# A change to a kernel

A Trainium2 kernel in raw Bass. Each change is traced through the code before it is run; then its result is given, and at the end why.

## The inputs

From the reference program:

~~~python
D_MODEL = 1024
BATCH = 1
SEQ = 1024
DEPTH = 1
ROPE_THETA = 500000.0
NORM_EPS = 1e-6
NEG_BIG = -1e30
MLA_HEADS = 8
MLA_NOPE_DIM = 64
MLA_ROPE_DIM = 32
MLA_V_DIM = 64
MLA_Q_RANK = 384
MLA_KV_RANK = 256
MLA_WIDTH = MLA_HEADS * MLA_V_DIM
Q_BLOCK = 128
DIL_HEADS = 8
DIL_HEAD_DIM = 64
DIL_WIDTH = DIL_HEADS * DIL_HEAD_DIM
DIL_ROT_DIM = DIL_HEAD_DIM // 4
DIL_BRANCHES = ((128, 1), (512, 4), (2048, 16))
MIX_WIDTH = MLA_WIDTH + DIL_WIDTH
IN_COLS = MLA_Q_RANK + MLA_KV_RANK + MLA_ROPE_DIM + 3 * DIL_WIDTH
N_EXPERTS = 16
EXPERT_FF = 1024
EC_CAPACITY_FACTOR = 2
N_MOD = 6
DEPTH_2 = 2
CTX_LEN = 256
GRID_W = 64
HEAD_DIM = 64
MIX_W = D_MODEL
A_HEADS = D_MODEL // (4 * HEAD_DIM)
A_DK = HEAD_DIM // 2
A_DV = HEAD_DIM
A_W = A_HEADS * HEAD_DIM
B_HEADS = 3 * D_MODEL // (8 * HEAD_DIM)
B_KV_HEADS = 2
B_W = B_HEADS * HEAD_DIM
B_KV_W = B_KV_HEADS * HEAD_DIM
C_HEADS = 3 * D_MODEL // (8 * HEAD_DIM)
C_W = C_HEADS * HEAD_DIM
WIN_H = 8
WIN_W = 16
EPS = 1e-6
def setup_inputs(seed=0):
    out = dict(first_inputs(seed))
    for name, value in second_inputs(seed + 1).items():
        if name != "x":
            out[name + "_2"] = value
    return out
def setup_inputs(seed=0):
    import zlib
    import numpy as np
    out = dict(_drawn_inputs(seed))
    spreads = {}
    factors = {'b_ada': 4.596,
     'g_mix': 8.0,
     'g_q': 8.0,
     'w_uq': 3.533,
     'g_kv': 8.0,
     'g_ffn': 5.449,
     'b_router': 8.0,
     'ctx_2': 3.383,
     'norm_g_2': 7.988,
     'b_ada_2': 8.0,
     'diff_q_norm_2': 8.0,
     'diff_k_norm_2': 8.0,
     'lambda_q1_2': 8.0,
     'lambda_k1_2': 8.0,
     'lambda_q2_2': 8.0,
     'lambda_k2_2': 8.0,
     'diff_subln_2': 8.0,
     'gqa_q_norm_2': 8.0,
     'gqa_k_norm_2': 8.0,
     'nat_q_norm_2': 8.0,
     'nat_k_norm_2': 8.0,
     'nat_rpb_2': 8.0}
    for name, (base, spread) in spreads.items():
        noise = np.random.default_rng([zlib.crc32(name.encode()), seed]).standard_normal(out[name].shape)
        drawn = base * np.exp(spread * noise) if base else spread * noise
        out[name] = jnp.asarray(drawn.astype(out[name].dtype))
    for name, factor in factors.items():
        out[name] = (out[name] * factor).astype(out[name].dtype)
    return out
~~~

## The kernel

This version passes the check below. Parts that the changes do not touch are left out, as marked.

~~~python
import itertools
import math
from contextlib import ExitStack
import concourse.bass as bass
import numpy as np
from concourse import mybir
F32 = mybir.dt.float32
F32R = mybir.dt.float32r
I32 = mybir.dt.int32
U32 = mybir.dt.uint32
ALU = mybir.AluOpType
ACT = mybir.ActivationFunctionType
AX = mybir.AxisListType
P = 128
D = 1024
KC = D // P
S = 1024
ST = S // P
CTX = 256
# ... lines 20 to 40 left out
GRID = 64
ROWS = S // GRID
# ... lines 43 to 50 left out
TC = P // ROWS
# ... lines 52 to 56 left out
def shape_constants():
# ... lines 58 to 61 left out
    row, col = (t % ROWS).astype(f), (t // ROWS).astype(f)
# ... lines 63 to 74 left out
    ci, r = np.arange(P)[:, None, None] // ROWS, np.arange(P)[:, None, None] % ROWS
    cj, kr = np.arange(3 * TC)[None, :, None], np.arange(ROWS)[None, None, :]
    r0 = np.clip(r - WH // 2, 0, ROWS - WH)
# ... lines 78 to 82 left out
def bias_layout(rpb):
    ci, r = np.arange(P)[:, None, None] // ROWS, np.arange(P)[:, None, None] % ROWS
    cj, kr = np.arange(3 * TC)[None, :, None], np.arange(ROWS)[None, None, :]
# ... lines 86 to 92 left out
def _build(nc, a, k, out, ctx):
# ... lines 94 to 96 left out
    def sem(name):
        sems.append(nc.alloc_semaphore(name))
        return sems[-1]
# ... lines 100 to 103 left out
    def keep(name, shape, dt=F32):
        return ctx.enter_context(nc.sbuf_tensor(name, shape, dt))
# ... lines 106 to 126 left out
    x_sb, x_part = twins(ctx, "x_sb", [P, ST * D])
# ... lines 128 to 136 left out
    h2_d = dram("h2_d", (S, D))
# ... lines 138 to 141 left out
    x_d, ctx_d = dram("x_d", (S, D)), dram("ctx_d", (CTX, D))
# ... lines 143 to 153 left out
    def mod_bias(first, count):
        for row, c0, c1 in [(a["b_ada"], 0, MOD1 // MN)] + [
                (a["b_ada_2"][l:l + 1, :], (MOD1 + l * MOD2) // MN, (MOD1 + (l + 1) * MOD2) // MN) for l in range(L2)]:
            lo, hi = max(c0, first), min(c1, first + count)
            if lo < hi:
                yield lo - first, hi - lo, row[:, (lo - c0) * MN:(hi - c0) * MN]
# ... lines 160 to 185 left out
    def stage_modulation():
# ... lines 187 to 192 left out
        with nc.sbuf_tensor("mod_cin", [P, KC, 3], F32) as c_in, \
# ... lines 194 to 220 left out
            def _(act):
                act.wait_ge(zeros, 1)
                mod_load_bias(act, b_sb, chunks[0], n, biases)
                act.dma_start(x_sb[:, :].rearrange("p (t d) -> p t d", d=D),
# ... lines 225 to 230 left out
                for t in range(ST):
                    scalar.activation(sqr[:, :], x_sb[:, t * D:(t + 1) * D], ACT.Square, accum_out=squares[:, t:t + 1])
# ... lines 233 to 261 left out
    def stage_norm(name, sources, g_row, hT, copies=(), ahead=None):
        kept = sem(f"{name}_kept")
        load, gcol, sq_in, sq_out = sem(f"{name}_ld"), sem(f"{name}_g"), sem(f"{name}_var"), sem(f"{name}_root")
        xn_full = sem(f"{name}_xn")
        t_full, a_free, v_free = sem(f"{name}_t"), sem(f"{name}_afree"), sem(f"{name}_vfree")
        n_src = len(sources)
        with nc.sbuf_tensor(f"{name}_cols", [P, 3 * n_src, KC], F32) as cols, \
# ... lines 269 to 275 left out
            def _(sp):
# ... lines 277 to 283 left out
                for dst, src in copies:
                    sp.dma_start(dst.rearrange("(t p) d -> p t d", p=P), src[:, :].rearrange("p (t d) -> p t d", d=D))\
                        .then_inc(kept, 16)
                sp.wait_ge(load, 48 * n_src)
                if copies:
                    sp.wait_ge(kept, 16 * len(copies))
            @block.scalar
            def _(act):
# ... lines 292 to 295 left out
                for i, (_, tiles, *_) in enumerate(sources):
                    if i == 0:
                        act.wait_ge(gcol, 1)
                    for t in range(tiles):
                        act.wait_ge(t_full, at + 1)
                        for c in range(KC // 2, KC):
                            scalar.activation(hT[:, c, at * P:(at + 1) * P], ps[:, at % 2, c, :], ACT.Identity,
# ... lines 303 to 306 left out
            def _(dve):
# ... lines 308 to 315 left out
                def scaled(at):
                    i, src, t = tiles_of[at]
                    if at >= 2:
                        dve.wait_ge(t_full, at - 1)
                    vector.tensor_scalar(xn[:, at % 2, :], src[:, t * D:(t + 1) * D], r[:, at:at + 1], None, ALU.mult)
                    dve.drain().then_inc(xn_full, 1)
                def modulated(at):
                    i = tiles_of[at][0]
                    dve.wait_ge(t_full, at + 1)
                    for c in range(KC // 2):
                        vector.tensor_scalar(hT[:, c, at * P:(at + 1) * P], ps[:, at % 2, c, :],
# ... lines 327 to 335 left out
            def _(pe):
                for at in range(total):
# ... lines 338 to 343 left out
                    mm.then_inc(t_full, 1)
# ... lines 345 to 352 left out
    def stage_product(name, hT, hT_part, nt, w, N, dst, ring):
# ... lines 354 to 359 left out
        store = [sem(f"{name}_st{j}") for j in range(2)]
        half = nt // 2
        wv = w.rearrange("(k p) n -> p k n", p=P)
        dv = dst.rearrange("(t p) n -> p t n", p=P)
        with ExitStack() as st_:
# ... lines 365 to 393 left out
            def _(act):
                def features(t):
                    tok = slice(t * P, (t + 1) * P)
                    scalar.activation(hH[:, :, tok].bitcast(F32R), hT[:, :, tok], ACT.Copy)
                    act.drain().then_inc(h_high, 1)
                def weights_high(n, i):
                    c0, c1 = pieces[i]
                    if i == 0:
                        act.wait_ge(w_in[n % 2], 16 * (n // 2 + 1))
                    scalar.activation(wH[:, n % 2, c0:c1, :].bitcast(F32R), w_sb[:, n % 2, c0:c1, :], ACT.Copy)
# ... lines 404 to 419 left out
            def _(dve):
                for t in range(nt):
                    tok = slice(t * P, (t + 1) * P)
                    dve.wait_ge(h_high, t + 1)
                    vector.tensor_tensor(hT_part[:, :, tok].bitcast(F32R), hT[:, :, tok], hH[:, :, tok], ALU.subtract)
                    dve.drain().then_inc(h_low, 1)
                    if t == 0:
                        for i, (c0, c1) in enumerate(pieces):
                            dve.wait_ge(w_high, i + 1)
                            vector.tensor_tensor(w_part[:, 0, c0:c1, :].bitcast(F32R), w_sb[:, 0, c0:c1, :],
                                                 wH[:, 0, c0:c1, :], ALU.subtract)
# ... lines 431 to 439 left out
            def _(pool):
                for n in range(tiles):
                    if n + 1 < tiles:
                        for i, (c0, c1) in enumerate(pieces):
                            w_ = (slice(None), (n + 1) % 2, slice(c0, c1), slice(None))
                            pool.wait_ge(w_high, (n + 1) * NP_ + i + 1)
                            pool.tensor_tensor(w_part[w_].bitcast(F32R), w_sb[w_], wH[w_], ALU.subtract).then_inc(w_low, 1)
                    pool.wait_ge(act_out, (n + 1) * half)
                    pool.wait_ge(dve_out, (n + 1) * half)
# ... lines 449 to 502 left out
    def stage_heads1():
# ... lines 504 to 516 left out
        with ExitStack() as st_:
            sb = lambda nm, shape: st_.enter_context(nc.sbuf_tensor(f"{n}_{nm}", shape, F32))
# ... lines 519 to 565 left out
            def _(dve):
                h = ROPE // 2
                def tables(t):
                    return [rot1[:, t, m:m + 1, c0:c1] for c0, c1 in ((0, 16), (16, NF)) for m in range(2)]
# ... lines 570 to 590 left out
                def heads(t):
# ... lines 592 to 596 left out
                    for b in range(2):
# ... lines 598 to 600 left out
                        for m, (half, w) in enumerate(((0, cosm), (1, sinm), (0, sinm), (1, cosm))):
                            vector.tensor_tensor(tmp[m][:, hs, :], qv[:, :, NOPE + half * h:NOPE + (half + 1) * h],
# ... lines 603 to 621 left out
            def _(act):
# ... lines 623 to 649 left out
                def finished(t):
                    if t >= 2:
                        act.wait_ge(t_st[t % 2], 128 * (t // 2))
                    for u, (m, c0, c1) in enumerate(UNITS):
                        act.wait_ge(tr, t * NU + (u + 1))
                        scale = (qscale, 1.0, 64 ** -0.5, 1.0)[m]
                        scalar.activation(outT[m][:, t % 2, LOW, c0:c1, :], tps[:, u % 2, 0:c1 - c0, :], ACT.Copy, scale=scale)
# ... lines 657 to 674 left out
            def _(pe):
# ... lines 676 to 680 left out
                def finished(t):
# ... lines 682 to 686 left out
                    for u, (m, c0, c1) in enumerate(UNITS):
                        if t * NU + u >= 2:
                            pe.wait_ge(ev, t * NU + u - 1)
                        for c in range(c0, c1):
                            mm = tensor.transpose(tps[:, u % 2, c - c0, :], srcs[m][:, c * P:(c + 1) * P], ident[:, :])
# ... lines 692 to 716 left out
            @block.gpsimd
            def _(pool):
                for t in range(ST):
                    for m in range(4):
                        pool.wait_ge(high, t * 4 + m + 1)
                        o = outT[m][:, t % 2]
                        pool.tensor_tensor(o[:, LOW].bitcast(F32R), o[:, LOW], o[:, HIGH], ALU.subtract).then_inc(low, 1)
    def stage_attention(name, loops, pp, addr, dq, sk, tiles, add_bias=None, extra=None,
                        aside=None, prepare=None, apart=False):
        nq, nt_k, dv = len(tiles), sk // P, 64
        steps = [(p, t, j) for p in range(pp) for t in range(nq) for j in range(2)]
        n, M = len(steps), len(steps) // 2
        RING = 4
        ld = [sem(f"{name}_ld{b}") for b in range(2)]
        ex0, tr0 = sem(f"{name}_ex0"), sem(f"{name}_tr0")
        sc, mx, ex, tr, eva, evd, pv, oc, ft, od = (
            sem(f"{name}_{s}") for s in ("sc", "mx", "ex", "tr", "eva", "evd", "pv", "oc", "ft", "od"))
        st = [sem(f"{name}_st{b}") for b in range(2)]
        stored = [sem(f"{name}_ok{b}") for b in range(2)]
        pv_credit = nq + 1
        wide = dq > 64
        stack = {32: [((HIGH, LOW, HIGH, LOW), (HIGH, HIGH, LOW, LOW))] * 2,
                 64: [((HIGH, LOW), (HIGH, HIGH))] * 2}.get(dq)
        count = [sum(b - a_ for a_, b in r) for r in tiles]
        spans = [[(0, r[0][1] - r[0][0]), (512, 512 + r[1][1] - r[1][0])] if apart and len(r) == 2 else
                 [(0, min(w, 512)), (512, w)] if w > 512 else [(0, w)] for r, w in zip(tiles, count)]
        widest = max(s[-1][1] for s in spans)
# ... lines 744 to 753 stand in the diff
        def parts_before(g):
            return sum(by_dve(t) is not None for _, t, _ in steps[:g])
        def starts(t):
            return (0, 512) if apart else itertools.accumulate([0] + [b - a_ for a_, b in tiles[t][:-1]])
        def pieces(t):
            for at, (a_, b) in zip(starts(t), tiles[t]):
                while a_ < b:
                    m = min(b - a_, 512 - at % 512)
                    yield at, a_, m
                    at, a_ = at + m, a_ + m
        def chunks(t):
            return [(at + i * P, c) for at, (a_, b) in zip(starts(t), tiles[t]) for i, c in enumerate(range(a_ // P, b // P))]
        def operands(b, q_, k_):
            if wide:
                for x in (HIGH, LOW):
                    yield qT[0:dq, x, b], q_[x]
                    for j in range(2):
                        yield kT[0:dq, x, b, j], k_[x][j]
                return
            for j in range(2):
                for m, (qx, kx) in enumerate(zip(*stack[j])):
                    rows = slice(m * dq, (m + 1) * dq)
                    yield qT[rows, 0, b, j], q_[qx][:, j, :]
                    yield kT[rows, 0, b, j], k_[kx][j]
                if dq == 64:
                    for m in range(2):
# ... lines 780 to 795 left out
        with ExitStack() as st_:
            sb = lambda nm, shape: st_.enter_context(nc.sbuf_tensor(f"{name}_{nm}", shape, F32))
# ... lines 798 to 801 left out
            prob, pT = sb("prob", [P, SB, widest]), sb("pT", [P, 2, 2, widest])
            nm = sb("nm", [P, SB])
            den, rd = sb("den", [P, RING, 2, 2]), sb("rd", [P, 2])
            oT, o = sb("oT", [P, P]), sb("o", [P, 2, nq, 2 * dv])
            ps = [st_.enter_context(nc.psum_tensor(f"{name}_ps{b}", [P, banks * 512], F32)) for b in range(SB)]
# ... lines 807 to 810 left out
            if extra is not None:
                extra_ready = sem(f"{name}_extra")
            if aside is not None:
                aside_done = sem(f"{name}_aside")
            @block.sync
            def _(sp):
                if extra is not None:
                    extra(sp, extra_ready)
                def body(it):
                    for p in range(pp):
                        b = p % 2
                        q_, k_, v_, _ = addr(it, p)
                        sp.wait_ge(pv, it * M + (p * nq + 1))
                        for dst, src in operands(b, q_, k_):
                            sp.dma_start(dst, src).then_inc(ld[b], 16)
                        for m, vj in enumerate(v_):
                            sp.dma_start(v[:, b, :, m * dv:(m + 1) * dv], vj.rearrange("(t p) d -> p t d", p=P)).then_inc(ld[b], 16)
                iterate(sp, body)
                if aside is not None:
                    sp.wait_ge(aside_done, 16 * aside(sp, aside_done))
            @block.tensor
            def _(pe):
                credit(pe, pv, pv_credit)
                def body(it):
                    def scores(h):
                        p, t, j = steps[h]
                        if t == 0 and j == 0:
# ... lines 838 to 845 stand in the diff
                                                   start=i == 0, stop=i == len(ab) - 1)
                        mm.then_inc(sc, 1)
                    def transposes(h):
# ... lines 849 to 855 stand in the diff
                                mm.then_inc(tr0, 1)
                        if by_dve(t):
                            mm.then_inc(tr, 1)
                    def values(m, second):
                        p, t, _ = steps[2 * m]
                        ch = chunks(t)
                        half = -(-len(ch) // 2)
                        if not second:
                            pe.wait_ge(eva, it * n + (2 * m + 2))
                            pe.wait_ge(evd, it * n + (2 * m + 2))
                        for c in range(half, len(ch)) if second else range(half):
                            for j in range(2):
                                at, key = ch[c]
                                mm = tensor.matmul(po[j * dv:(j + 1) * dv, 0:P], v[:, p % 2, key, j * dv:(j + 1) * dv],
                                                   pT[:, m % 2, j, at:at + P], start=c == 0, stop=c == len(ch) - 1)
                        if second:
                            mm.then_inc(pv, 1)
                    def turned(m):
                        pe.wait_ge(oc, it * M + (m + 1))
                        if m:
                            pe.wait_ge(od, it * M + m)
                        tensor.transpose(pf[:, 0:P], oT[:, :], ident[:, :]).then_inc(ft, 1)
                    for h in range(n + 4 + LAG):
                        g = h - LAG
                        if h < n:
                            scores(h)
                        if 0 <= g < n:
                            transposes(g)
                        if g % 2 == 0 and g >= 4:
                            turned((g - 4) // 2)
                        if g % 2 == 0 and 2 <= g < n + 2:
                            values((g - 2) // 2, False)
                        if g % 2 and 3 <= g < n + 3:
                            values((g - 3) // 2, True)
                iterate(pe, body)
            @block.vector
            def _(dve):
                if extra is not None:
                    dve.wait_ge(extra_ready, 16)
                if prepare is not None:
                    prepare(dve)
                def body(it):
                    def turned_part(g):
                        if 0 <= g < n:
                            p, t, j = steps[g]
                            if by_dve(t):
                                dve.wait_ge(tr, it * parts_before(n) + parts_before(g + 1))
                                cols = slice(*by_dve(t))
                                vector.tensor_copy(pT[:, g // 2 % 2, j, cols], ps[g % SB][:, cols])
                                dve.drain()
                            credit(dve, evd, 1)
                    for h in range(n + 4 + LAG):
                        g = h - LAG
# ... lines 909 to 915 stand in the diff
                            dve.drain()
                            if t == 0:
                                dve.wait_ge(stored[p % 2], turn(it, p))
                            dve.wait_ge(ft, it * M + (m + 1))
                            for j in range(2):
                                s = slice(j * dv, (j + 1) * dv)
                                vector.tensor_scalar(o[:, p % 2, t, s], pf[:, s], rd[:, j:j + 1], None, ALU.mult)
                            dve.drain().then_inc(od, 1)
                        if h < n:
                            p, t, j = steps[h]
                            dve.wait_ge(sc, it * n + (h + 1))
                            most = nm[:, h % SB:h % SB + 1]
                            if add_bias is not None:
                                pause(dve, ticks)
                                add_bias(dve, ps[h % SB], most, p, j, t)
                            else:
                                vector.tensor_reduce(most, ps[h % SB][:, 0:count[t]], AX.X, ALU.max, negate=True)
                            dve.drain().then_inc(mx, 1)
                        turned_part(g)
                iterate(dve, body)
            @block.scalar
            def _(act):
                def body(it):
                    for h in range(n + 3 + LAG):
                        g = h - LAG
                        if g % 2 == 0 and g >= 4:
                            m = (g - 4) // 2
                            act.wait_ge(pv, it * M + (m + 1 + pv_credit))
                            if m:
                                act.wait_ge(ft, it * M + m)
                            scalar.activation(oT[:, :], po[:, 0:P], ACT.Copy)
                            act.drain().then_inc(oc, 1)
                        if 0 <= g < n:
                            p, t, j = steps[g]
                            act.wait_ge(tr0, it * n + (g + 1))
                            cols = slice(*by_act(t))
                            scalar.activation(pT[:, g // 2 % 2, j, cols], ps[g % SB][:, cols], ACT.Copy)
                            act.drain().then_inc(eva, 1)
                        if h < n:
                            p, t, j = steps[h]
                            m = h // 2
                            act.wait_ge(mx, it * n + (h + 1))
# ... lines 958 to 965 stand in the diff
                                                      accum_out=den[:, m % RING, x, j:j + 1])
                                act.drain().then_inc((ex0, ex)[x], 1)
                iterate(act, body)
            @block.gpsimd
            def _(pool):
                for b in range(2):
                    credit(pool, stored[b], 1)
                def body(it):
                    for p in range(pp):
                        b = p % 2
                        pool.wait_ge(od, it * M + (p + 1) * nq)
                        pool.dma_start(addr(it, p)[3].rearrange("(t p) d -> p t d", p=P), o[:, b]).then_inc(st[b], 16)
                        pool.wait_ge(st[b], turn(it, p) * 16)
                        credit(pool, stored[b], 1)
                iterate(pool, body)
    def stage_out(name, w_sb, w_part, nt, load_tile, make_y, gates, targets, n_loads, setup=None, n_setup=0,
                  setup_dve=None, setup_act=None, on_act=None, bufs=None, store=None, squared=False):
        gl, y_full, t_full, y_high, y_low, w_high, w_low, mm_done, out_done = (
            sem(f"{name}_{s}") for s in ("gl", "y", "t", "yhigh", "ylow", "whigh", "wlow", "mm", "out"))
        tl = [sem(f"{name}_in{j}") for j in range(2)]
        summed, stored = sem(f"{name}_summed"), sem(f"{name}_stored")
        with ExitStack() as st_:
            sb = lambda nm, shape: st_.enter_context(nc.sbuf_tensor(f"{name}_{nm}", shape, F32))
            g_sb = sb("g", [P, len(targets), D])
            yT, tmp = sb("yT", [P, 2, 2, KC, P]), sb("tmp", [P, D])
            wH = sb("wH", [P, KC, D])
            env = bufs(sb) if bufs else None
# ... lines 993 to 1000 left out
            def _(sp):
# ... lines 1002 to 1006 left out
                for t in range(1, nt):
                    if t >= 2:
                        sp.wait_ge(t_full, t - 1)
# ... lines 1010 to 1012 left out
            def _(pe):
                def transposes(t):
# ... lines 1015 to 1019 left out
                    mm.then_inc(t_full, 1)
# ... lines 1021 to 1038 left out
            def _(act):
                def weights_high(c0, c1):
                    for c in range(c0, c1):
# ... lines 1042 to 1046 left out
                for t in range(nt + 3):
                    if t < nt:
                        if on_act:
                            on_act(act, t, tl[t % 2], env)
                        act.wait_ge(t_full, t + 1)
# ... lines 1052 to 1064 left out
            def _(dve):
                def weights_low(c0, c1):
                    for c in range(c0, c1):
# ... lines 1068 to 1076 left out
                        dve.wait_ge(tl[t % 2], (t // 2 + 1) * 16 * n_loads)
                        if make_y:
                            make_y(dve, t, y_sb, env)
                            dve.drain()
                        credit(dve, y_full, 1)
                    if 1 <= t <= nt:
                        dve.wait_ge(y_high, t)
                        vector.tensor_tensor(yT[:, (t - 1) % 2, LOW].bitcast(F32R), tp[:, :, :], yT[:, (t - 1) % 2, HIGH],
                                             ALU.subtract)
                        dve.drain().then_inc(y_low, 1)
                    if t == 1:
                        weights_low(W0, KC)
                    if t >= 2:
                        m, x_, at = where[t - 2]
                        dve.wait_ge(mm_done, t - 1)
                        vector.tensor_tensor(tmp[:, :], ps[:, t % 2, :], g_sb[:, m, :], ALU.mult)
                        dve.drain().then_inc(out_done, 1)
                        xt = x_[:, at * D:(at + 1) * D]
                        vector.tensor_tensor(xt, xt, tmp[:, :], ALU.add)
                        dve.drain().then_inc(summed, 1)
            if store:
                @block.gpsimd
                def _(pool):
                    for t in range(nt):
                        pool.wait_ge(summed, t + 1)
                        store(pool, t, stored)
                    pool.wait_ge(stored, 16 * TC * nt)
    def stage_router(affT):
        n = "rt"
        ld, var, root, gd, kept = (sem(f"{n}_{s}") for s in ("ld", "var", "root", "gd", "kept"))
        h_full, t_full, hT_full, lg, soft, ex, at_full, at_out, st, soft_out = (
            sem(f"{n}_{s}") for s in ("h", "t", "hT", "lg", "max", "ex", "aT", "aTo", "st", "so"))
        chunks = MOD_ROUTER
        NM = len(chunks)
        mod_w = [sem(f"{n}_mw{j}") for j in range(MW)]
        mod_ps, mod_rows, mod_zero, mod_b, mod_out = (sem(f"{n}_{s}") for s in ("mps", "mrows", "mzero", "mb", "mout"))
        n_bias = 4 * len(list(mod_bias(chunks[0], NM)))
        with ExitStack() as st_:
            sb = lambda nm, shape: st_.enter_context(nc.sbuf_tensor(f"{n}_{nm}", shape, F32))
            mw_sb, mrow, mb_sb = sb("mw", [P, MW, KC, MN]), sb("mrow", [P, NM, MC4]), sb("mb", [P, NM, MC4])
            gb, scb, shb = sb("g", [P, D]), sb("sc", [P, D]), sb("sh", [P, D])
            wr, br = sb("wr", [P, KC, E]), sb("br", [P, E])
            ss = squares[:, 0:ST]
            rt, r, tm = (sb(x, [P, ST]) for x in ("rt", "r", "tm"))
            h2 = sb("h2", [P, 2, D])
            hT = sb("hT", [P, KC, P])
            lgt, aff = sb("lgt", [P, E]), sb("aff", [P, E])
            nm, den, rd = sb("nm", [P, 1]), sb("den", [P, 1]), sb("rd", [P, 1])
            tp = st_.enter_context(nc.psum_tensor(n + "_tp", [P, KC, P], F32))
            mp = st_.enter_context(nc.psum_tensor(n + "_mp", [P, MW, 512], F32))
            lp = st_.enter_context(nc.psum_tensor(n + "_lp", [P, 512], F32))
            ap_ = st_.enter_context(nc.psum_tensor(n + "_ap", [P, 2, 512], F32))
            block = st_.enter_context(nc.Block())
            @block.sync
            def _(sp):
                sp.dma_start(gb[:, :], over_partitions(a["g_ffn"], D)).then_inc(ld, 16)
                sp.dma_start(scb[:, :], over_partitions(mod_d[0:1, 4 * D:5 * D], D)).then_inc(ld, 16)
                sp.dma_start(shb[:, :], over_partitions(mod_d[0:1, 3 * D:4 * D], D)).then_inc(ld, 16)
                sp.dma_start(wr[:, :, :], a["w_router"][0].rearrange("(k p) e -> p k e", p=P)).then_inc(ld, 16)
                sp.dma_start(br[:, :], over_partitions(a["b_router"], E)).then_inc(ld, 16)
                for i, t in enumerate(chunks):
                    if i >= MW:
                        sp.wait_ge(mod_ps, i - MW + 1)
                    sp.dma_start(mw_sb[:, i % MW], mod_weights(t)).then_inc(mod_w[i % MW], 16)
                    if i == 0:
                        sp.wait_ge(mod_zero, 1)
                        mod_load_bias(sp, mb_sb, chunks[0], NM, mod_b)
                sp.wait_ge(ld, 80)
                sp.wait_ge(mod_rows, NM)
                mod_store(sp, mrow, chunks[0], NM, mod_out)
                sp.wait_ge(mod_out, 16 * 4)
            @block.scalar
            def _(act):
                act.wait_ge(var, 1)
                scalar.activation(rt[:, :], ss, ACT.Sqrt)
                act.drain().then_inc(root, 1)
                for t in range(ST):
                    act.wait_ge(t_full, t + 1)
                    if t:
# ... lines 1156 to 1166 stand in the diff
                rstd(dve, var, root, ss, rt[:, :], r[:, :], tm[:, :], 1)
                vector.memset(mb_sb[:, :, :], 0.0)
                dve.drain().then_inc(mod_zero, 1)
                dve.wait_ge(ld, 80)
                vector.scalar_tensor_tensor(gb[:, :], scb[:, :], 1.0, gb[:, :], ALU.add, ALU.mult)
                dve.drain().then_inc(gd, 1)
                def features(t):
                    b = t % 2
                    if t >= 2:
                        dve.wait_ge(st, 16 * (t - 1))
                    vector.scalar_tensor_tensor(h2[:, b, :], x_sb[:, t * D:(t + 1) * D], r[:, t:t + 1], gb[:, :],
                                                ALU.mult, ALU.mult)
                    dve.drain()
                    vector.tensor_tensor(h2[:, b, :], h2[:, b, :], shb[:, :], ALU.add)
                    dve.drain().then_inc(h_full, 1)
                features(0)
                dve.wait_ge(mod_b, 16 * n_bias)
                for t in range(ST):
                    if t + 1 < ST:
                        features(t + 1)
                    dve.wait_ge(lg, t + 1)
                    vector.tensor_tensor(lgt[:, :], lp[:, 0:E], br[:, :], ALU.add)
                    dve.drain()
                    vector.tensor_reduce(nm[:, :], lgt[:, :], AX.X, ALU.max, negate=True)
                    dve.drain().then_inc(soft, 1)
                    dve.wait_ge(ex, t + 1)
                    vector.reciprocal(rd[:, :], den[:, :])
                    dve.drain()
                    vector.tensor_scalar(aff[:, :], aff[:, :], rd[:, 0:1], None, ALU.mult)
                    dve.drain().then_inc(soft_out, 1)
                    mod_sum(dve, t, mrow, mb_sb, mp, mod_ps, mod_rows)
                    dve.wait_ge(at_full, t + 1)
                    vector.tensor_copy(affT[:, t * P:(t + 1) * P], ap_[0:E, t % 2, 0:P])
                dve.drain().then_inc(at_out, 1)
            @block.tensor
            def _(pe):
                def turned(t):
                    pe.wait_ge(h_full, t + 1)
                    if t:
                        pe.wait_ge(hT_full, t)
                    for c in range(KC):
                        mm = tensor.transpose(tp[:, c, :], h2[:, t % 2, c * P:(c + 1) * P], ident[:, :])
                    mm.then_inc(t_full, 1)
                pe.wait_ge(ld, 80)
                turned(0)
                for t in range(ST):
                    pe.wait_ge(hT_full, t + 1)
                    if t:
                        pe.wait_ge(soft, t)
                    for c in range(KC):
                        mm = tensor.matmul(lp[:, 0:E], hT[:, c, :], wr[:, c, :], start=c == 0, stop=c == KC - 1)
                    mm.then_inc(lg, 1)
                    if t + 1 < ST:
                        turned(t + 1)
                    mod_product(pe, t, mw_sb, mp, mod_w, mod_rows, mod_ps)
                    pe.wait_ge(soft_out, t + 1)
                    tensor.transpose(ap_[0:E, t % 2, 0:P], aff[:, :], ident[:, :]).then_inc(at_full, 1)
# ... lines 1224 to 1236 stand in the diff
        order = [(GATE, 0), (UP, 0)]
        for e in range(1, E):
            order += [(GATE, e), (UP, e), (DOWN, e - 1)]
        order += [(DOWN, E - 1)]
        return [(m, e, s_) for m, e in order for s_ in range(4)]
    def expert_rows(m, e, s_):
        return (a["w_gate"][0], a["w_up"][0], a["w_down"][0])[m][e, s_ * 2 * P:(s_ + 1) * 2 * P, :]\
            .rearrange("(k p) n -> p k n", p=P)
    def stage_choose(affT, gate_c, idx_c, to_c, ring, wl):
        chunks = MOD_CHOICE
        NM = len(chunks)
        mod_w = [sem(f"ch_mw{j}") for j in range(MW)]
        mod_ps, mod_rows, mod_zero, mod_b, mod_out = (sem(f"ch_{s}") for s in ("mps", "mrows", "mzero", "mb", "mout"))
        n_bias = 4 * len(list(mod_bias(chunks[0], NM)))
        found, tp_full = sem("ch_found"), sem("ch_t")
        with nc.sbuf_tensor("ch_vals", [E, CAP], F32) as vals, nc.sbuf_tensor("ch_idx", [E, CAP], U32) as idx, \
                nc.sbuf_tensor("ch_idxf", [E, CAP], F32) as idxf, \
                nc.sbuf_tensor("ch_row", [E, CAP], U32) as row, nc.sbuf_tensor("ch_col", [E, CAP], U32) as col, \
                nc.sbuf_tensor("ch_rowf", [E, CAP], F32) as rowf, nc.sbuf_tensor("ch_colf", [E, CAP], F32) as colf, \
                nc.sbuf_tensor("ch_mw", [P, MW, KC, MN], F32) as mw_sb, \
                nc.sbuf_tensor("ch_mrow", [P, NM, MC4], F32) as mrow, nc.sbuf_tensor("ch_mb", [P, NM, MC4], F32) as mb_sb, \
                nc.psum_tensor("ch_mp", [P, MW, 512], F32) as mp, \
                nc.psum_tensor("ch_ps", [P, 3, 512], F32) as ps, nc.Block() as block:
            @block.sync
            def _(sp):
                def experts(c0, c1):
                    for c, (m, e, s_) in list(enumerate(expert_chunks()))[c0:c1]:
# ... lines 1264 to 1276 left out
            def _(dve):
# ... lines 1278 to 1294 left out
                vector.tensor_single_scalar(col[:, :], idx[:, :], GRID - 1, ALU.bitwise_and)
# ... lines 1296 to 1299 left out
                vector.scalar_tensor_tensor(rowf[:, :], colf[:, :], float(ROWS), rowf[:, :], ALU.mult, ALU.add)
# ... lines 1301 to 1314 left out
    def stage_experts(gate_c, idx_c, to_c, w_sb, w_part, wl):
        n = "ex"
# ... lines 1317 to 1327 left out
        with ExitStack() as st_:
            sb = lambda nm, shape, dt=F32: st_.enter_context(nc.sbuf_tensor(f"{n}_{nm}", shape, dt))
            wH = sb("high", [P, HL, 2, D])
            gt = x_sb[:, 0:D]
            xe, xT, sg, h, hT, y = sb("xe", [P, D]), sb("xT", [P, 2, KC, P]), sb("sg", [P, D]), sb("h", [P, D]), \
                sb("hT", [P, 2, KC, P]), sb("y", [P, D])
# ... lines 1334 to 1343 left out
            def _(pool):
                def gather(e):
                    pause(pool, ticks)
                    pool.indirect_dma_start(xe[:, :], None, h2_d, bass.IndirectOffsetOnAxis(ap=idx_c[:, e:e + 1], axis=0))\
                        .then_inc(gath, 16)
                def scatter(e):
# ... lines 1350 to 1353 left out
                    pool.indirect_dma_start(x_d, bass.IndirectOffsetOnAxis(ap=to_c[:, e:e + 1], axis=0), y[:, :], None,
# ... lines 1355 to 1370 left out
            def _(pe):
# ... lines 1372 to 1383 left out
                def chunk(c):
                    m, e, s_ = chunks[c]
                    lhs, out_ = ((xT, pg), (xT, pu), (hT, pd))[m]
# ... lines 1387 to 1413 left out
            def _(act):
# ... lines 1415 to 1432 left out
                def hidden(e):
# ... lines 1434 to 1436 left out
                    scalar.activation(hT[:, HIGH].bitcast(F32R), pd[:, :].rearrange("p (c t) -> p c t", t=P), ACT.Copy)
# ... lines 1438 to 1453 left out
            def _(dve):
# ... lines 1455 to 1464 left out
                def turned(e):
                    dve.wait_ge(hT_high, e + 1)
                    vector.tensor_tensor(hT[:, LOW].bitcast(F32R), pd[:, :].rearrange("p (c t) -> p c t", t=P), hT[:, HIGH],
# ... lines 1468 to 1498 left out
    def stage_close1():
# ... lines 1500 to 1503 left out
        with ExitStack() as st_:
            sb = lambda nm, shape: st_.enter_context(nc.sbuf_tensor(f"{n}_{nm}", shape, F32))
# ... lines 1506 to 1509 left out
            def _(sp):
                for t in range(ST):
                    sp.dma_start(x_sb[:, t * D:(t + 1) * D], x_d[t * P:(t + 1) * P, :]).then_inc(xl[t], 16)
# ... lines 1513 to 1516 left out
            def _(act):
# ... lines 1518 to 1522 left out
                for i, (t0, t1) in enumerate(halves_):
                    for t in range(t0, t1):
                        act.wait_ge(xl[t], 16)
                        summed(x_sb[:, t * D:(t + 1) * D], ss[:, t:t + 1])
# ... lines 1527 to 1530 left out
                for t in range(ST):
                    act.wait_ge(normed, t + 1)
                    summed(x_sb[:, t * D:(t + 1) * D], squares[:, t:t + 1])
            @block.vector
            def _(dve):
                for i, (t0, t1) in enumerate(halves_):
# ... lines 1537 to 1541 left out
                    for t in range(t0, t1):
                        xt = x_sb[:, t * D:(t + 1) * D]
                        vector.scalar_tensor_tensor(xt, xt, r[:, t:t + 1], gf[:, :], ALU.mult, ALU.mult)
                        dve.drain().then_inc(normed, 1)
    def stage_project2(l, hT, hT_part, ring, last):
        n = f"pr{l}"
        N, LAG, RAW, ZR, WS = 512, 3, 2, 2, 3
# ... lines 1549 to 1580 left out
        with ExitStack() as st_:
            sb = lambda nm, shape: st_.enter_context(nc.sbuf_tensor(f"{n}_{nm}", shape, F32))
# ... lines 1583 to 1602 left out
            def _(pe):
# ... lines 1604 to 1612 left out
                for g in range(len(steps) + LAG):
                    if g < len(steps):
# ... lines 1615 to 1622 left out
                        c0, c1 = wanted(c, t)
                        for kk in range(KC):
# ... lines 1625 to 1627 left out
                            for m, (x, w) in enumerate(((hH, wH), (hH, w_part), (hL, wH))):
                                mm = tensor.matmul(ps[:, g % 4, c0:c1], x.bitcast(F32R), w[:, i % WS, kk, c0:c1].bitcast(F32R),
                                                   start=kk == 0 and m == 0, stop=kk == KC - 1 and m == 2)
                        mm.then_inc(mm_done, 1)
                    if g - LAG in qk:
                        transposes(g - LAG)
            @block.scalar
            def _(act):
# ... lines 1636 to 1643 left out
                def features(t):
                    scalar.activation(high_of(t).rearrange("p (k s) -> p k s", s=P).bitcast(F32R),
                                      hT[:, :, t * P:(t + 1) * P], ACT.Copy)
# ... lines 1647 to 1659 left out
                for g in range(len(steps) + LAG + 1):
                    if g < len(steps):
# ... lines 1662 to 1664 left out
                        if w < N:
# ... lines 1666 to 1668 left out
                            c0, c1 = max(w, wanted(c, t)[0]), wanted(c, t)[1]
                            scalar.activation(rb[:, i % RAW, c0:c1], ps[:, g % 4, c0:c1], ACT.Copy)
# ... lines 1671 to 1681 left out
                    if g - LAG in qk:
                        turned(g - LAG)
# ... lines 1684 to 1686 left out
            def _(dve):
                def low(part, x, high):
                    vector.tensor_tensor(part.bitcast(F32R), x, high, ALU.subtract)
                for t in range(ST2 + 1):
                    if t < ST2:
                        dve.wait_ge(h_high, t + 1)
                        low(hT_part[:, :, t * P:(t + 1) * P], hT[:, :, t * P:(t + 1) * P], high_of(t).rearrange("p (k s) -> p k s", s=P))
# ... lines 1694 to 1744 left out
            def _(pool):
                for g in range(len(steps) + LAG):
                    if g in raw:
# ... lines 1748 to 1751 left out
                        c0, c1 = max(w, wanted(c, t)[0]), wanted(c, t)[1]
                        pool.dma_start(proj2[t * P:(t + 1) * P, c * N + c0:c * N + c1], rb[:, i % RAW, c0:c1]).then_inc(rs[i % RAW], 16)
                    if g - LAG in qk:
                        c, t = steps[g - LAG]
                        q, nm_ = qk.index(g - LAG), QK[c][0] // P
# ... lines 1757 to 1769 left out
    def stage_out2(l, w_sb, w_part, last):
# ... lines 1771 to 1799 left out
        def load_tile(sp, t, s, y_sb, e):
# ... lines 1801 to 1803 left out
            for c0, cols, g0 in ((0, 256, GA0), (256, 384, GB0), (640, 384, GN0)):
                sp.dma_start(e["gin"][:, j, c0:c0 + cols], proj2[tok, g0:g0 + cols]).then_inc(s, 16)
# ... lines 1806 to 1832 left out
        def store_tile(pool, t, s):
            for ci in range(TC):
                pool.dma_start(by_columns(out[0])[ci][:, t, :], x_sb[ci * ROWS:(ci + 1) * ROWS, t * D:(t + 1) * D]).then_inc(s, 16)
        targets = [(x_sb, ST)] + ([] if last else [(ctx_sb, CT)])
# ... lines 1837 to 1845 left out
    def first_block():
        stage_angles()
        with ExitStack() as held:
            hT, hT_part = twins(held, "hT1", [P, KC, S])
            ring, ahead = weight_ring(held, "p1", a["w_in"][0], IN1 // 6, (0, 1))
            stage_norm("n1", [(x_sb, ST, 0, D, 0)], a["g_mix"], hT, ahead=ahead)
            stage_product("p1", hT, hT_part, ST, a["w_in"][0], IN1 // 6, proj1, ring)
# ... lines 1853 to 1883 left out
        stage_out("o1", w_out, w_out_part, ST, load_y, None, [(0, 2 * D)], [(x_sb, ST)], 1, squared=True)
        ctx1.close()
        with nc.sbuf_tensor("gate_c", [P, E], F32) as gate_c, nc.sbuf_tensor("idx_c", [P, E], U32) as idx_c, \
                nc.sbuf_tensor("to_c", [P, E], U32) as to_c:
            with nc.sbuf_tensor("affT", [E, S], F32) as affT, ExitStack() as held:
# ... lines 1889 to 1894 left out
    def second_layer(l, last):
        base = MOD1 + l * MOD2
        with ExitStack() as held:
            hT, hT_part = twins(held, f"hT2{l}", [P, KC, S2])
            ring, ahead = weight_ring(held, f"pr{l}", a["w_in_2"][l], 512, COLUMN_TILES[0:3])
            stage_norm(f"n2{l}", [(x_sb, ST, 1, base + D, base), (ctx_sb, CT, 2, base + D, base)],
                       a["norm_g_2"][l:l + 1, :], hT, copies=[(x_d, x_sb), (ctx_d, ctx_sb)], ahead=ahead)
            stage_project2(l, hT, hT_part, ring, last)
# ... lines 1903 to 1915 left out
        def streams(sp, s):
            for dst, src in ((x_sb, x_d), (ctx_sb, ctx_d)):
# ... lines 1918 to 1925 left out
        with nc.sbuf_tensor(f"G{l}", [P, HC, NEARB], F32) as G, nc.sbuf_tensor(f"nearm{l}", [P, 1, NEARK + 2 * P], F32) as mask, \
# ... lines 1927 to 1948 left out
            def bias(dve, scores, most, p, j, t):
                c0, c1 = (512, 512 + CTX) if t < ST else (0, CTX)
                vector.tensor_tensor_reduce(scores[:, c0:c1], scores[:, c0:c1], zeros[:, :], -1.0,
# ... lines 1952 to 1959 left out
            stage_attention(f"ac{l}", 1, 3, near, HD, S2, tiles, bias, prepare=masked, apart=True,
# ... lines 1961 to 1988 left out
~~~

## The check

Each version is built for the chip and then run in the instruction-level simulator with its race detector on. The run must end, and the outputs must be finite and agree with the reference within bounds. A version can fail by a data race, a semaphore race, a deadlock, NaN or inf, wrong values, a read of memory that it has not written, or a refusal by the build. The simulator fills memory that was never written with NaN and refuses most reads of bytes that still belong to an earlier tile. The race detector takes semaphore waits and drains, with what follows from them, as order. Queue order serves between TensorE's matmuls and transposes, except in the row-tile case below; on another engine it does not order a compute instruction's write after an earlier compute instruction's read, whatever the distance. It also counts as data races, when nothing orders them, two engines on one PSUM bank and 32-partition quadrant, reads included; two matmuls from different row tiles of one tiling mode into one bank and quadrant; and two Pool instructions in which different Q7 cores both read or both write the same 16 partitions, the cores being counted from each operand's start partition. A wait on an engine's compute instruction covers its earlier compute instructions. Most reads of SBUF or PSUM bytes last written under another tensor's name are refused, padding included.

## Change 1, to the kernel above

~~~diff
--- before.py
+++ after.py
@@ -744,10 +744,12 @@
         banks = -(-widest // 512)
         SB = 6 // banks
         LAG = SB - 1
+        rises = [s if apart or len(s) == 1 else [(0, s[-1][1])] if SB == 3 else
+                 [(0, (banks - 1) * 512), ((banks - 1) * 512, s[-1][1])] for s in spans]
         def by_act(t):
             if len(spans[t]) == 1 or (add_bias is not None and not apart):
                 return (0, spans[t][-1][1])
-            return spans[t][0] if apart else (0, (banks - 1) * 512)
+            return spans[t][0] if apart else (0, 512)
         def by_dve(t):
             c0, c1 = by_act(t)[1], spans[t][-1][1]
             return (max(c0, spans[t][-1][0]), c1) if c0 < c1 else None
@@ -838,8 +840,9 @@
                             pe.wait_ge(ld[p % 2], turn(it, p) * 16 * (n_loads + 2))
                         if h >= SB:
                             pe.wait_ge(eva, it * n + (h - LAG))
-                            pe.wait_ge(evd, it * n + (h - LAG))
                         for at, key, m in pieces(t):
+                            if h >= SB and (at == 512 or by_act(t) != (0, 512)):
+                                pe.wait_ge(evd, it * n + (h - LAG))
                             ab = passes(p % 2, j, t * P, key, m)
                             for i, (q, kk) in enumerate(ab):
                                 mm = tensor.matmul(ps[h % SB][:, at:at + m], q.bitcast(F32R), kk.bitcast(F32R),
@@ -849,7 +852,7 @@
                         t = steps[h][1]
                         pe.wait_ge(ex0, it * n + (h + 1))
                         for c, _ in chunks(t):
-                            if len(spans[t]) == 2 and c == spans[t][1][0]:
+                            if len(rises[t]) == 2 and c == rises[t][1][0]:
                                 pe.wait_ge(ex, it * n + (h + 1))
                             mm = tensor.transpose(ps[h % SB][:, c:c + P], prob[:, h % SB, c:c + P], ident[:, :])
                             if c + P == by_act(t)[1]:
@@ -909,7 +912,7 @@
                         if g % 2 and g >= 5:
                             m = (g - 5) // 2
                             p, t, _ = steps[2 * m]
-                            if len(spans[t]) == 2:
+                            if len(rises[t]) == 2:
                                 vector.tensor_tensor(den[:, m % RING, 0, :], den[:, m % RING, 0, :], den[:, m % RING, 1, :], ALU.add)
                                 dve.drain()
                             vector.reciprocal(rd[:, :], den[:, m % RING, 0, :])
@@ -958,8 +961,8 @@
                             if m >= RING:
                                 act.wait_ge(od, it * M + (m - RING + 1))
                             for x in range(2):
-                                if x < len(spans[t]):
-                                    c0, c1 = spans[t][x]
+                                if x < len(rises[t]):
+                                    c0, c1 = rises[t][x]
                                     scalar.activation(prob[:, h % SB, c0:c1], ps[h % SB][:, c0:c1], ACT.Exp,
                                                       bias=nm[:, h % SB:h % SB + 1],
                                                       scale=-1.0 if add_bias is not None else 1.0,
@@ -1156,11 +1159,13 @@
                         act.wait_ge(lg, t)
                     scalar.activation(hT[:, :, :], tp[:, :, :], ACT.Copy)
                     act.drain().then_inc(hT_full, 1)
+                    act.dma_start(h2_d[t * P:(t + 1) * P, :], h2[:, t % 2, :]).then_inc(st, 16)
                     act.wait_ge(soft, t + 1)
                     if t:
                         act.wait_ge(at_full, t)
                     scalar.activation(aff[:, :], lgt[:, :], ACT.Exp, bias=nm[:, 0:1], accum_out=den[:, 0:1])
                     act.drain().then_inc(ex, 1)
+                act.wait_ge(st, 16 * ST)
             @block.vector
             def _(dve):
                 vector.tensor_scalar(ss, ss, 1.0 / D, EPS, ALU.mult, ALU.add)
@@ -1224,13 +1229,11 @@
             @block.gpsimd
             def _(pool):
                 pool.wait_ge(gd, 1)
-                for t in range(ST):
-                    pool.wait_ge(h_full, t + 1)
-                    pool.dma_start(h2_d[t * P:(t + 1) * P, :], h2[:, t % 2, :]).then_inc(st, 16)
-                    pool.wait_ge(st, 16 * (t + 1))
-                    pool.dma_start(x_d.rearrange("(c r) d -> r c d", r=ROWS)[t * P // GRID:(t + 1) * P // GRID],
-                                   x_sb[:, t * D:(t + 1) * D]).then_inc(kept, 16)
-                pool.wait_ge(kept, 16 * ST)
+                for r in range(ROWS):
+                    t, half = r // (P // GRID), r % (P // GRID)
+                    pool.dma_start(x_d.rearrange("(c r) d -> r c d", r=ROWS)[r],
+                                   x_sb[half * GRID:(half + 1) * GRID, t * D:(t + 1) * D]).then_inc(kept, 16)
+                pool.wait_ge(kept, 16 * ROWS)
     EX_RING = 11
     def expert_chunks():
         GATE, UP, DOWN = range(3)
~~~

### Trace

1. The diff, hunk by hunk.
   - Hunk 1 adds `rises` (Exp column ranges) and narrows `by_act` to `(0, 512)` for two-span tiles that are not apart.
   - Hunk 2 moves the PE wait on `evd` into the loop over `pieces(t)`, under a condition. It touches the `ps[h % SB]` banks.
   - Hunk 3 tests `rises[t]` for the PE wait on `ex`.
   - Hunk 4 tests `rises[t]` before the two halves of `den` are added.
   - Hunk 5 makes the Exp run over `rises[t]`.
   - Hunk 6 has ScalarE issue the `h2_d` store, incrementing `st` by 16, with a final wait `st >= 16 * ST`.
   - Hunk 7 removes the store and its per-tile waits from Pool, and splits the `x_d` store into 16 DMAs of 64 partitions on `kept`.

2. Hunk 1, values.
   - With `widest` 1024, `banks` = 2, SB = 3 and LAG = 2. `rises` is one range `(0, w)`, and without a bias `by_act` is `(0, 512)` as before.
   - With `widest` 1280, `banks` = 3, SB = 2 and LAG = 1. `rises` is `(0, 1024), (1024, 1280)`. `by_act` becomes `(0, 512)` and `by_dve` becomes `(512, 1280)`.
   - A tile of 513 to 1024 keys inside a three-bank stage would give an empty second range. The tile lists are in lines left out, so no fault is claimed.

3. Hunk 2, bank 0. Does PE write bank 0 of `ps[h % SB]` while VectorE still reads it?
   - For h = 3 and SB = 3, PE waits `eva >= it*n + 1`, so the ScalarE copy of step 0 is over. ScalarE's Exp of step 0 precedes that copy and is covered by it. VectorE's max on step 0 preceded that Exp through `mx`.
   - The only VectorE access left from step 0 is `ps[g % SB][:, cols]`, and `by_dve` starts at 512 or later for two-span tiles. It therefore reads bank 1 or later, while PE writes bank 0.
   - Where `by_act` of the present tile is not `(0, 512)`, every piece waits for `evd`. If the previous occupant had a single span, `by_dve` is None and VectorE reads nothing.
   - Bank 0 closes on the 512 start of `by_dve`.

4. Hunk 2, later banks. Can a piece land beyond column 512 before the wait?
   - `m = min(b - a_, 512 - at % 512)` cuts at 512. Any non-apart tile wider than 512 therefore has a piece with `at == 512`, and `starts` gives 512 itself when apart.
   - That piece waits `evd`, and later pieces on PE follow it. With SB = 2, bank 2 at column 1024 comes after that same wait.

5. Hunk 3, transposes over scores.
   - With one rise, `ex0` follows the whole Exp, so skipping `ex` is sound. Both semaphores still rise, since `act.drain().then_inc((ex0, ex)[x], 1)` runs for each x.
   - With three banks, transposes go into banks 0 and 1 while the second Exp reads bank 2. PE waits `ex` at c = 1024.
   - `tr0` now fires at c + P = 512, so ScalarE copies bank 0 while PE writes bank 1. These are different banks.
   - VectorE's copy waits `tr`, which follows the last transpose.

6. Does ScalarE rewrite `prob[:, h % SB]` before the old transposes have read it? ScalarE waits `mx`, VectorE gave it after `sc`, and PE issued `scores(h)` after `transposes(h - SB)`. A wait on an engine's compute instruction covers its earlier compute instructions, so the rewrite is ordered.
   - `pT` reuse keeps its order too. `values(m - 2, True)` stands at g = 2m - 1, before `transposes(2m)` raises `tr0`.

7. Hunks 4 and 5, `den`. With one rise only index 0 is written, and the add is skipped by the same test. With two rises both halves are written and added. An Exp across two banks is one ScalarE read, and the Trainium skill says one instruction may read multiple PSUM banks on trn2.

8. Hunk 6, does the DMA read finished data? ScalarE waits `t_full >= t + 1`. PE raised that after `pe.wait_ge(h_full, t + 1)`, and VectorE raised `h_full` on a drain. The source bytes of `h2[:, t % 2, :]` are therefore landed. A DMA issued from ScalarE, SBUF to DRAM in one dtype, is legal.

9. Hunk 6, which waits left with the Pool block? The removed block had `pool.wait_ge(st, 16 * (t + 1))` after each store, so at most one store was in flight and `st` grew in order. ScalarE has no wait on `st` inside its loop; the only one is `act.wait_ge(st, 16 * ST)` after it.

10. Can two stores be in flight while VectorE waits on `st`? Trips by hand:
    - ScalarE trip 0: `t_full >= 1`, copy `hT`, issue store 0 from slot 0, then `soft >= 1` and Exp.
    - VectorE trip 0: `features(1)` writes slot 1 with no wait on `st`, then softmax, then `at_full >= 1`.
    - PE trip 0: matmul raises `lg` to 1, and `turned(1)` raises `t_full` to 2.
    - ScalarE trip 1: `t_full >= 2`, `lg >= 1`, copy, issue store 1 from slot 1. None of these waits depends on store 0 having landed.
    - VectorE trip 1: `features(2)` waits `st >= 16 * (2 - 1)` = 16, then overwrites slot 0.

11. What satisfies `st >= 16`? Stores 0 and 1 may both be in flight and each contributes 16 in parts. The Trainium skill states that a DMA's completion semaphore counts up to 16 engines that finish separately. It also states that with two DMAs in flight on one semaphore, a wait for the first can pass on the second's early increments, and that completion is not FIFO per issuing engine.
    - Eight engines of store 0 and eight of store 1 give 16 while store 0 still reads `h2[:, 0]`. The wait can be met by different increments.

12. Does another line order store 1 after store 0? ScalarE's waits before store 1 are `soft >= 1`, `t_full >= 2` and `lg >= 1`. Their sources are VectorE and PE, neither of which had waited on `st` by then. So no.
    - A middle trip repeats it: `features(5)` waits `st >= 64` for stores 0 to 3, while store 4 is issued after `t_full >= 5` and `lg >= 4`, independent of store 3.
    - At the end, `features(7)` waits 96 while store 6 can already be issued. The closing wait for 128 needs all stores and is exact.

13. Hunk 7, the `x_d` mapping. For r = 0, t = 0 and half = 0, so partitions 0 to 63 go to row 0. For r = 5, t = 2 and half = 1, so partitions 64 to 127. For r = 15, t = 7 and half = 1. The old form sent partition `(r % 2) * 64 + c` to `[r, c]`, the same bytes. Sixteen DMAs on `kept` are met only by the full total `16 * ROWS` = 256, so no mixing arises. `x_sb` is only read in the printed router lines.

14. Weighing. The attention hunks hold on the printed lines; the unseen tile widths leave a small doubt. The router's `st` wait is certain to have unordered increments from `features(2)` onward, independent of values. The same gap exposes the write of `h2[:, 0]` against store 0's read, but the root is a wait that the wrong increments can meet. The forecast is a semaphore race on `st` in the router stage.

Verdict before the run: it fails with a semaphore race (chance of passing: 7 in 100).

### Result

The version failed with a semaphore race.

~~~text
SemaphoreRace: DVE (I-8714) waits for semaphore $166 rt_st >= 16, which can be met by Activation (I-8601) (incremented it to 16) and also by Activation (I-8609) (incremented it to 32): on hardware the wait may pass after either.
~~~

## Trying a fix

Steps 10 to 12 found this fault. I-8714 is VectorE's `st` wait for 16 in `features(2)`; I-8601 and I-8609 are ScalarE's stores 0 and 1, taking $166 to 16 and 32. A repair can separate or order them; one semaphore per `h2` slot does so without stalling ScalarE between stores.

~~~diff
--- before.py
+++ after.py
@@ -1108,6 +1108,7 @@
         n = "rt"
         ld, var, root, gd, kept = (sem(f"{n}_{s}") for s in ("ld", "var", "root", "gd", "kept"))
-        h_full, t_full, hT_full, lg, soft, ex, at_full, at_out, st, soft_out = (
-            sem(f"{n}_{s}") for s in ("h", "t", "hT", "lg", "max", "ex", "aT", "aTo", "st", "so"))
+        h_full, t_full, hT_full, lg, soft, ex, at_full, at_out, soft_out = (
+            sem(f"{n}_{s}") for s in ("h", "t", "hT", "lg", "max", "ex", "aT", "aTo", "so"))
+        st = [sem(f"{n}_st{j}") for j in range(2)]
         chunks = MOD_ROUTER
         NM = len(chunks)
@@ -1160,5 +1161,5 @@
                     scalar.activation(hT[:, :, :], tp[:, :, :], ACT.Copy)
                     act.drain().then_inc(hT_full, 1)
-                    act.dma_start(h2_d[t * P:(t + 1) * P, :], h2[:, t % 2, :]).then_inc(st, 16)
+                    act.dma_start(h2_d[t * P:(t + 1) * P, :], h2[:, t % 2, :]).then_inc(st[t % 2], 16)
                     act.wait_ge(soft, t + 1)
                     if t:
@@ -1166,5 +1167,6 @@
                     scalar.activation(aff[:, :], lgt[:, :], ACT.Exp, bias=nm[:, 0:1], accum_out=den[:, 0:1])
                     act.drain().then_inc(ex, 1)
-                act.wait_ge(st, 16 * ST)
+                for j in range(2):
+                    act.wait_ge(st[j], 16 * (ST // 2))
             @block.vector
             def _(dve):
@@ -1179,5 +1181,5 @@
                     b = t % 2
                     if t >= 2:
-                        dve.wait_ge(st, 16 * (t - 1))
+                        dve.wait_ge(st[b], 16 * (t // 2))
                     vector.scalar_tensor_tensor(h2[:, b, :], x_sb[:, t * D:(t + 1) * D], r[:, t:t + 1], gb[:, :],
                                                 ALU.mult, ALU.mult)
~~~

Before `features(t)`, slot b has had exactly `t // 2` stores, so the wait needs all of them. The slot's next store follows `h_full` and `t_full`, hence follows that wait. Each slot ends at 64, which ScalarE awaits. One more semaphore is used, likely within the budget. `kept` is awaited only at its full total. The remaining risk is a fault in the later attention stages, whose tile widths are not printed; it is small beside the cure. Chance of passing: 88 in 100.

The patched version passed the check.

The run confirms the repair and that no second fault hid behind the first; the patched version was not run on a chip. The patch cures the fault: each `h2` slot has its own count, and ScalarE can still issue store 1 before store 0 has landed. It gives up one more semaphore and no part of the change. The attention hunks and the split `x_d` store passed together with it, none tested alone.

## Why change 1 failed

The deciding rule, from the Trainium skill's page "DMA: Bandwidth & Descriptors", is that when two DMAs in flight share one semaphore, a wait for less than their full total does not show that the first has landed. Before the change, Pool's `pool.wait_ge(st, 16 * (t + 1))` after each store kept one store in flight. On a chip VectorE could overwrite `h2[:, 0, :]` while store 0 still reads it, so a chip is exposed too (not run).

The trace in hindsight. Steps 9 to 12 decided it and hold: the removed per-tile wait, the recount of ScalarE's waits before store 1, and the mixed count of 16 at `features(2)`. The exposed overwrite of `h2[:, 0]` named in step 14 comes from the same gap, and the patched version lacks it. Step 2 left open the tile widths of a three-bank stage, which rest on left-out lines; the patched version keeps those attention hunks, so the check accepts them, while the chip remains not run.

To carry over. When a store moves to another queue and its per-trip completion wait goes with the old block, list what the new issuer waits for between two stores. If two can be in flight on one semaphore, an intermediate count does not show that the first has landed; a semaphore per buffer slot does, provided each slot's next store is ordered after that wait or after the landing of the slot's earlier stores.
